# A change to a kernel

A Trainium2 kernel in raw Bass. Each change is traced through the code before it is run; then its result is given, and at the end why.

## The inputs

From the reference program:

~~~python
D_MODEL = 1024
BATCH = 1
SEQ = 512
DEPTH = 1
N_HEADS = 16
HEAD_DIM = 64
N_KV = 4
HPG = N_HEADS // N_KV
ATTN_DIM = N_HEADS * HEAD_DIM
KV_DIM = N_KV * HEAD_DIM
CMP_BLOCK = 32
CMP_STRIDE = 16
CMP_HIDDEN = 256
SEL_BLOCK = 64
N_SEL = 16
WINDOW = 512
Q_BLOCK = 128
FORCE_BONUS = 1e4
LRU_WIDTH = 1024
LRU_BLOCKS = 16
LRU_BW = LRU_WIDTH // LRU_BLOCKS
CONV_W = 4
LRU_C = 8.0
D_FF = -(-8 * D_MODEL // 768) * 256
IN_DIM = ATTN_DIM + 6 * KV_DIM + 3 * N_HEADS + 2 * LRU_WIDTH + 2 * D_MODEL
EPS = 1e-6
DEPTH_2 = 2
GRID_W = 64
ROPE_THETA = 10000.0
NEG_INF = -1e30
N_GROUPS = 4
GROUP_WIDTH = D_MODEL // N_GROUPS
MIX_WIDTH = N_GROUPS * GROUP_WIDTH
D_FF_2 = 256 * ((8 * D_MODEL // 3 + 255) // 256)
NA_HEAD_DIM = 64
NA_HEADS = GROUP_WIDTH // NA_HEAD_DIM
NA_KH = 8
NA_KW = 16
MLA_HEADS = 4
MLA_V = GROUP_WIDTH // MLA_HEADS
MLA_NOPE = 64
MLA_ROPE = 32
MLA_Q_RANK = D_MODEL // 4
MLA_KV_RANK = D_MODEL // 8
DIFF_HEADS = 4
DIFF_V = GROUP_WIDTH // DIFF_HEADS
def setup_inputs(seed=0):
    out = dict(first_inputs(seed))
    for name, value in second_inputs(seed + 1).items():
        if name != "x":
            out[name + "_2"] = value
    return out
def setup_inputs(seed=0):
    import zlib
    import numpy as np
    out = dict(_drawn_inputs(seed))
    spreads = {}
    factors = {'norm1_g': 4.44,
     'q_norm_g': 8.0,
     'k_norm_g': 8.0,
     'cmp_pos_k': 8.0,
     'cmp_b1_k': 8.0,
     'cmp_b2_k': 8.0,
     'cmp_b1_v': 6.263,
     'cmp_b2_v': 3.48,
     'lru_ba': 8.0,
     'lru_bi': 8.0,
     'norm2_g': 3.509,
     'na_q_norm_2': 4.889,
     'na_k_norm_2': 4.862,
     'mla_q_lat_norm_2': 4.467,
     'mla_q_norm_2': 5.121,
     'mla_k_norm_2': 4.423,
     'diff_q_norm_2': 5.297,
     'diff_k_norm_2': 7.058,
     'diff_subln_2': 2.979,
     'gqa_q_norm_2': 6.218,
     'gqa_k_norm_2': 5.61,
     'ffn2_norm_2': 2.892,
     't5_bias_2': 3.555,
     'na_rpb_2': 4.652}
    for name, (base, spread) in spreads.items():
        noise = np.random.default_rng([zlib.crc32(name.encode()), seed]).standard_normal(out[name].shape)
        drawn = base * np.exp(spread * noise) if base else spread * noise
        out[name] = __import__('jax').numpy.asarray(drawn.astype(out[name].dtype))
    for name, factor in factors.items():
        out[name] = (out[name] * factor).astype(out[name].dtype)
    return out
~~~

## The kernel

This version passes the check below. Parts that the changes do not touch are left out, as marked.

~~~python
from contextlib import ExitStack
import math
import numpy as np
import concourse.bass as bass
from concourse import mybir
F32 = mybir.dt.float32
F32R = mybir.dt.float32r
ACT = mybir.ActivationFunctionType
ALU = mybir.AluOpType
AX = mybir.AxisListType
P = 128
T = 512
TB = T // P
D = 1024
KC = D // P
F = 2816
FC = F // P
EPS = 1e-6
RING = 4
AHEAD = 3
UNIT = KC * P
NH, NG, HPG, HD = 16, 4, 4, 64
ATT = NH * HD
KV = NG * HD
CMP_L, CMP_S, CMP_H = 32, 16, 256
# ... lines 26 to 34 left out
LAYERS = 2
# ... lines 36 to 43 left out
MD = MN + MR
BUCKETS, MAXDIST = 32, 128
# ... lines 46 to 48 left out
        self.sem, self.total, self.base = sem, 0, 0
    def up(self, times=1, by=1):
        self.total += times * by
        return self.sem, by
    def at(self, n):
        return self.sem, n + self.base
    def all(self):
        return self.sem, self.total
# ... lines 57 to 59 left out
    rows, at = {}, [0, 0]
    def add(t, name, n):
        rows[name] = (t, at[t])
# ... lines 63 to 100 left out
        for i, (rows, h0) in enumerate(chunks):
# ... lines 102 to 232 left out
        for loads in ([len(entry)] if isinstance(entry, list) else [1] * (2 * FC)):
# ... lines 234 to 237 left out
def load_weights(k, upto):
# ... lines 239 to 269 left out
def act_splits(k, act, n):
    while k.act_next <= min(n, k.units - 1):
        act_split(k, act, k.act_next)
        k.act_next += 1
def dve_splits(k, dve, n):
    while k.dve_next <= min(n, k.units - 1):
        dve_split(k, dve, k.dve_next)
        k.dve_next += 1
# ... lines 278 to 286 left out
        last = mm(out, whi, lo(kc), start=False, stop=stop and kc == kcs - 1)
    return last
def first_unit(k, pe, first):
    sem, total = first
# ... lines 291 to 294 left out
def handover(k, pe_waits=True):
# ... lines 296 to 300 left out
    def _(pe):
        pe.drain().then_inc(k.pe_finished.sem, 1)
        for other in ("scalar", "vector", "gpsimd") if pe_waits else ():
            pe.wait_ge(done[other], n)
    @k.block.scalar
    def _(act):
        act.drain().then_inc(k.act_finished.sem, 1)
        for other in ("tensor", "vector", "gpsimd"):
            act.wait_ge(done[other], n)
    @k.block.vector
    def _(dve):
        dve.drain().then_inc(k.dve_finished.sem, 1)
        for other in ("tensor", "scalar", "gpsimd"):
            dve.wait_ge(done[other], n)
    @k.block.gpsimd
    def _(pool):
        pool.drain().then_inc(k.pool_finished.sem, 1)
        for other in ("tensor", "scalar", "vector"):
            pool.wait_ge(done[other], n)
    stage(k)
def update(k, make, write, written, gain, units=0, close=None):
# ... lines 322 to 326 left out
    def _(pe):
        for j in range(KC):
            make(pe, j)
    squares, summed = k.sq_used.at(KC - 1), k.ssum_done.up()
    def sum_squares(pe):
        pe.wait_ge(*squares)
        nc.tensor.matmul(ssum[:, :], k.ones[:, :], k.sq[:, 0, :], start=True, stop=True).then_inc(*summed)
        if close:
            pe.wait_ge(*gained)
            nc.tensor.matmul(k.bank[5][:, :], k.ones[:, :], close[1][:, 0, :], start=True, stop=True)\
                .then_inc(*k.close_link.up())
    k.sum_squares, gained = sum_squares, k.gsq_used.at(KC - 1)
# ... lines 339 to 400 left out
def add_product(k, hi, lo, kcs, scale, ready):
    nc, n0, c0, per = k.nc, k.unit, k.chunk, len(kcs)
    sem, total = ready.all()
    def make(pe, j):
# ... lines 405 to 407 left out
        at = 0
# ... lines 409 to 415 left out
    def write(dve, j):
        dve.wait_ge(k.units_done.sem, n0 + (j + 1) * per)
        nc.vector.scalar_tensor_tensor(out=k.xT[:, j, :], in0=k.bank[(c0 + j) % 4][:, :], scalar=scale,
                                       in1=k.xT[:, j, :], op0=ALU.mult, op1=ALU.add).then_inc(k.acc_read.sem, 1)
    k.chunk += KC
    return make, write, lambda j: (k.acc_read.sem, c0 + j + 1)
def ffn(k, scale, gain, closed=None, close=None, out=None):
    nc = k.nc
    stage(k)
    with ExitStack() as mem:
        def sb(name, shape, dt=F32):
            return mem.enter_context(nc.sbuf_tensor(k.name(name), shape, dt))
        uhi, ulo = sb("uhi", [P, FC, T], F32R), sb("ulo", [P, FC, T], F32R)
        gate, up, th = sb("gate", [P, 2, T]), sb("up", [P, 2, T]), sb("th", [P, 2, T])
        n0, c0, loops = k.unit, k.chunk, FC // 2
        bank = [k.bank[(c0 + u) % 4] for u in range(4)]
# ... lines 432 to 462 left out
        def _(dve):
# ... lines 464 to 488 left out
            if closed is not None:
                root = k.sq[:, 1, :]
                dve.wait_ge(*k.close_root.all())
                nc.vector.reciprocal(root, root).then_inc(*k.close_root.up())
                dve.wait_ge(*k.close_root.all())
                for j in range(KC):
                    nc.vector.scalar_tensor_tensor(out=k.xT[:, j, :], in0=k.xT[:, j, :], scalar=closed[:, j:j + 1],
                                                   in1=root, op0=ALU.mult, op1=ALU.mult).then_inc(*k.x_new.up())
                dve.wait_ge(*k.x_new.all())
# ... lines 498 to 505 left out
        handover(k, pe_waits=False)
def project(k, chunks, into, heads, norms=None):
# ... lines 508 to 511 left out
    bank = lambda c: k.bank[(c0 + c) % 4]
# ... lines 513 to 521 left out
    def _(pe):
        inputs = first_unit(k, pe, k.h_lo.all())
        for c in range(n + 1):
            if c < n:
                rows = chunks[c]["rows"]
                pe.wait_ge(k.lo_split.sem, n0 + c + 1)
                if c0 + c >= 4:
                    pe.wait_ge(k.acc_read.sem, c0 + c - 3)
                products(k, bank(c)[0:rows, :], (n0 + c) % RING, KC, rows, 0, lambda j: k.hhi[:, j, :],
# ... lines 531 to 536 stand in the diff
                if i == 0:
                    pe.wait_ge(*k.stage_ready)
                pe.wait_ge(*k.sq_ready.at(i + 1))
                nc.tensor.matmul(k.bank[4][0:heads, :], into[0:rows, chunks[c - 1]["norm"], :], k.sq[0:rows, i % 2, :],
                                 start=i == 0, stop=i == len(normed) - 1).then_inc(*k.sq_used.up())
# ... lines 542 to 555 left out
    def _(act):
        for c in range(n + 1):
            act_splits(k, act, n0 + min(c, n - 1) + AHEAD)
            if c < n:
                ch = chunks[c]
                if "norm" in ch:
                    i = normed.index(c)
                    act.wait_ge(k.acc_read.sem, c0 + c + 1)
                    if i >= 2:
                        act.wait_ge(*k.sq_used.at(i - 1))
                    nc.scalar.activation(k.sq[0:ch["rows"], i % 2, :], ch["dest"], ACT.Square)\
                        .then_inc(*k.sq_ready.up())
                if "blocks" in ch:
                    for h, (both, hi, _) in enumerate(ch["blocks"]):
                        act.wait_ge(*k.both_ready.at(2 * blocked.index(c) + h + 1))
                        nc.scalar.copy(hi, both).then_inc(*k.dup_hi.up())
# ... lines 572 to 578 left out
            if c == scaled:
                act.wait_ge(*k.sq_used.at(len(normed)))
                nc.scalar.activation(rn[0:heads, :], k.bank[4][0:heads, :], ACT.Sqrt, bias=k.eps[0:heads, 0:1])\
                    .then_inc(*k.std_ready.up())
                act.wait_ge(*k.rn_ready.at(1))
                nc.scalar.copy(rhi[0:heads, :], rn[0:heads, :]).then_inc(*k.rn_split.up())
            for i in beside(c):
                if "reorder" in items[i]:
                    act.wait_ge(*k.xn_done.at(i + 1))
                    nc.scalar.copy(*items[i]["reorder"]).then_inc(*k.reordered.up())
    @k.block.vector
    def _(dve):
        dve.wait_ge(*k.rinv_ready.all())
# ... lines 592 to 605 left out
        def low(c):
            for h, (both, hi, lo) in enumerate(chunks[c]["blocks"]):
                dve.wait_ge(*k.dup_hi.at(2 * blocked.index(c) + h + 1))
                nc.vector.tensor_tensor(lo, both, hi.bitcast(F32), ALU.subtract).then_inc(*k.dup_lo.up())
        for c in range(n + 1):
            dve_splits(k, dve, n0 + min(c, n - 1) + AHEAD)
            if c < n:
# ... lines 613 to 615 left out
                if c in turned and turned.index(c) >= 2:
                    dve.wait_ge(k.tiles_turned.sem, int(turn_end[turned.index(c) - 1]))
# ... lines 618 to 623 stand in the diff
                add_positions(c)
            if c == scaled:
                dve.wait_ge(*k.std_ready.at(1))
                nc.vector.reciprocal(rn[0:heads, :], rn[0:heads, :]).then_inc(*k.rn_ready.up())
                dve.wait_ge(*k.rn_split.at(1))
                nc.vector.tensor_tensor(rlo[0:heads, :], rn[0:heads, :], rhi[0:heads, :].bitcast(F32), ALU.subtract)\
                    .then_inc(*k.rn_ready.up())
            for i in beside(c):
                dve.wait_ge(*k.spread_done.at(i + 1))
                nc.vector.scalar_tensor_tensor(out=items[i]["out"], in0=items[i]["src"], scalar=items[i]["gain"],
                                               in1=k.bank[5 - i % 2][:, :], op0=ALU.mult, op1=ALU.mult)\
# ... lines 635 to 640 stand in the diff
        last = k.nc.tensor.matmul(k.bank[5 - i % 2][0:item["rows"], :], back[0:heads, item["norm"], 0:item["rows"]],
                                  part[0:heads, :], start=part is rhi, stop=part is rlo)
    last.then_inc(*k.spread_done.up())
def turn_tiles(k, pe, chunk):
    for b in range(0, len(chunk["turn"]), 4):
# ... lines 646 to 649 left out
        for e, src in enumerate(chunk["turn"][b:b + 4]):
            rows = chunk["turn_rows"]
            last = k.nc.tensor.transpose(k.bank[6 + j % 2][:, e * P:e * P + rows[1] - rows[0]], src,
                                         k.ident[rows[0]:rows[1], rows[0]:rows[1]])
        last.then_inc(k.tiles_turned.sem, 1)
def copy_tiles(k, act, chunk):
    for b in range(0, len(chunk["turn"]), 4):
# ... lines 657 to 660 left out
        src = k.bank[6 + j % 2][:, :].rearrange("p (e c) -> p e c", e=4)[:, :, 0:width]
        if "heads" in chunk:
            src = src.rearrange("p e (h d) -> p e h d", h=chunk["heads"])
        k.nc.scalar.copy(chunk["tiles"][:, b:b + 4], src).then_inc(k.tiles_copied.sem, 1)
def head_scales(k, rn, rhi, rlo, heads):
# ... lines 666 to 668 left out
    def _(act):
        act.wait_ge(*used)
        nc.scalar.activation(rn[0:heads, :], k.bank[4][0:heads, :], ACT.Sqrt, bias=k.eps[0:heads, 0:1])\
            .then_inc(*k.std_ready.up())
    ready = k.std_ready.all()
    @k.block.vector
    def _(dve):
        dve.wait_ge(*ready)
        nc.vector.reciprocal(rn[0:heads, :], rn[0:heads, :]).then_inc(*k.rn_ready.up())
    inverted = k.rn_ready.all()
    @k.block.scalar
    def _(act):
        act.wait_ge(*inverted)
        nc.scalar.copy(rhi[0:heads, :], rn[0:heads, :]).then_inc(*k.rn_split.up())
    high = k.rn_split.all()
    @k.block.vector
    def _(dve):
        dve.wait_ge(*high)
        nc.vector.tensor_tensor(rlo[0:heads, :], rn[0:heads, :], rhi[0:heads, :].bitcast(F32), ALU.subtract)\
            .then_inc(*k.rn_ready.up())
# ... lines 689 to 710 left out
                nc.tensor.matmul(k.bank[7][0:it["rows"], :], it["rope"][0][0:it["rows"], 0:it["rows"]],
                                 tmp[0:it["rows"], r % 2, :], start=True, stop=True).then_inc(*k.rot_done.up())
    @k.block.scalar
    def _(act):
        for i in range(n):
            it = items[i]
            if "split" in it:
                act.wait_ge(*k.xn_done.at(i + 1))
                nc.scalar.copy(it["split"][0], it["out"]).then_inc(*k.lat_hi.up())
# ... lines 720 to 743 left out
                last = nc.vector.scalar_tensor_tensor(out=part, in0=it["src"][a:b], scalar=it["gain"][a:b],
                                                      in1=k.bank[5 - i % 2][a:b, :], op0=ALU.mult, op1=ALU.mult)
# ... lines 746 to 756 left out
    def _(pool):
        for r, i in enumerate(ropes):
            rows = items[i]["rows"]
            pool.wait_ge(*k.xn_done.at(i + 1))
            if r >= 1:
                pool.wait_ge(*k.rope_out.at(r))
            nc.gpsimd.tensor_tensor(tmp[0:rows, 3, :], tmp[0:rows, r % 2, :], items[i]["rope"][1][0:rows, :], ALU.mult)\
                .then_inc(*k.rope_cos.up())
def attention(k, groups, mem, builds=(), bias_ready=None, ready=None, splits=None):
    nc = k.nc
    stage(k)
    sb = lambda name, shape: mem.enter_context(nc.sbuf_tensor(k.name(name), shape, F32))
    prob, probT = sb("prob", [P, 2, T]), sb("probT", [P, 3, T])
    low, scale = sb("low", [P, 8]), sb("scale", [P, 4, TB])
# ... lines 771 to 839 left out
    def _(dve):
        def finish(g):
            r = scale[:, g % 4, :]
            dve.wait_ge(*k.pv_done.at(TB * (g + 1)))
            nc.vector.reciprocal(r, mixed(g)[:, :, HD]).then_inc(*k.scale_ready.up())
# ... lines 845 to 857 left out
        for t in range(n + late):
            if t < n:
# ... lines 860 to 862 left out
                col, bias = low[:, t % 8:t % 8 + 1], steps[t]["bias"]
# ... lines 864 to 879 left out
    def _(pool):
        for a, g in enumerate(adds):
            pool.wait_ge(*k.o_read.at(g + 1))
            if a >= 1:
                pool.wait_ge(*k.o_added.at(a))
            out = groups[g]["out"]
            nc.gpsimd.tensor_tensor(out, out, part[:, a % 2, :].rearrange("p (t d) -> p t d", t=TB), ALU.add)\
                .then_inc(*k.o_added.up())
def gelu_steps(k, z, zz, act_ready, dve_ready, z_ready):
    nc = k.nc
    def on_act(act, use):
        act.wait_ge(*z_ready(use))
        nc.scalar.activation(zz(use), z(use), ACT.Square).then_inc(*act_ready.up())
    def on_act_tanh(act, use):
        act.wait_ge(*dve_ready.at(2 * use + 2))
        nc.scalar.activation(zz(use), zz(use), ACT.Tanh, scale=math.sqrt(2.0 / math.pi)).then_inc(*act_ready.up())
# ... lines 896 to 900 left out
    def on_dve_end(dve, use, link):
        dve.wait_ge(*act_ready.at(2 * use + 2))
        nc.vector.tensor_scalar(zz(use), zz(use), 0.5, 0.5, ALU.mult, ALU.add).then_inc(*link.up())
# ... lines 904 to 958 stand in the diff
def first_block(k, w):
    nc = k.nc
    with ExitStack() as block_mem:
        def sb(name, shape, dt=F32, mem=block_mem, side=None):
            return mem.enter_context(nc.sbuf_tensor(k.name(name), shape, dt, side=side))
        with ExitStack() as att_mem:
            def asb(name, shape, dt=F32):
                return sb(name, shape, dt, att_mem)
            kT = asb("kT", [P, 4, T])
            vals = [asb(f"vals{b}", [P, TB, NG, HD + 1]) for b in range(2)]
            gates = asb("gates", [P, TB, 3 * NH])
            kcmp, vcmp = asb("kcmp", [P, NG, 32]), asb("vcmp", [P, NG, HPG * HD])
            otok = asb("otok", [P, TB, ATT])
            q_mem = att_mem.enter_context(ExitStack())
            with ExitStack() as scale_mem:
                ssb = lambda name, shape, dt=F32: sb(name, shape, dt, scale_mem, "right")
                back = ssb("back1", [NORM1_HEADS, 12, P], F32R)
# ... lines 976 to 984 stand in the diff
                        compress(k, w, mem, dhi, dlo, kcmp, vcmp, gates)
                        handover(k)
                q = sb("q", [P, NH, T], F32, q_mem)
                cmp_mem = ExitStack()
                bias, mask = sb("cmpbias", [P, TB, NH * 32], F32, cmp_mem), sb("cmpmask", [P, TB, 32], F32, cmp_mem)
                @k.block.gpsimd
                def _(pool):
                    pool.dma_start(bias[:, :, :], k.consts["cmpbias"]).then_inc(*k.stage_landed.up(by=16))
                    pool.dma_start(mask[:, :, :], k.consts["cmpmask"]).then_inc(*k.stage_landed.up(by=16))
                first_norms(k, otok, q, kT, back, scales)
                handover(k)
            with cmp_mem as mem:
                compressed_attention(k, mem, q, kcmp, vcmp, gates, otok, bias, mask)
# ... lines 998 to 1010 left out
def first_projection(k, mem, otok, kT, vals, gates, dhi, dlo, back, scales):
    nc = k.nc
    sb = lambda name, shape: mem.enter_context(nc.sbuf_tensor(k.name(name), shape, F32))
    into, tmp, both = sb("into1", [P, 12, NORM1_HEADS]), sb("proj", [P, 2, T]), sb("both", [P, 2, CMP_S, 32])
    @k.block.gpsimd
    def _(pool):
        for b in range(2):
            pool.memset(vals[b][:, :, :, HD], 1.0).then_inc(*k.q_zero.up())
        pool.dma_start(into[:, :, :], k.consts["into1"]).then_inc(*k.stage_landed.up(by=16))
        pool.dma_start(back[:, :, :], k.consts["back1"].bitcast(F32R)).then_inc(*k.stage_landed.up(by=16))
# ... lines 1021 to 1023 left out
    def _(dve):
        for b in range(2):
            for e in range(2):
                nc.vector.tensor_copy(swapped[64 * e:64 * e + 64, b, :], pos[b][64 - 64 * e:P - 64 * e, 0:16])\
                    .then_inc(*k.small_ready.up())
        dve.wait_ge(*k.small_ready.all())
# ... lines 1030 to 1036 left out
        chunks.append(dict(rows=P, dest=raw_queries(otok, c), norm=c))
# ... lines 1038 to 1043 left out
    chunks.append(dict(rows=3 * NH, dest=tmp[0:3 * NH, 0, :], turn_rows=(0, 3 * NH),
                       turn=[tmp[0:3 * NH, 0, i * P:(i + 1) * P] for i in range(TB)], tiles=gates[:, :, :]))
    project(k, chunks, into, NORM1_HEADS)
    head_scales(k, *scales, NORM1_HEADS)
def first_norms(k, otok, q, kT, back, scales):
    nc = k.nc
    gain = k.std[:, 0:1]
    @k.block.gpsimd
    def _(pool):
        for c in range(0, NH, HPG):
            r = 64 * (1 - c // HPG % 2)
            pool.memset(q[r:r + HD, c:c + HPG, :], 0.0).then_inc(*k.q_zero.up())
    @k.block.vector
    def _(dve):
        nc.vector.tensor_scalar(gain, vector(k, "q_norm_g")[:, 0:1], -HD ** -0.5, None, ALU.mult)\
            .then_inc(*k.small_ready.up())
        dve.wait_ge(*k.small_ready.all())
# ... lines 1061 to 1063 left out
        items.append(dict(norm=c, rows=P, src=raw_queries(otok, c), out=None, parts=halves, gain=gain))
    items += [dict(norm=KC + c, rows=P, src=kT[:, c, :], out=kT[:, c, :],
                   gain=vector(k, "k_norm_g", 1 + c // 2)[:, 0:1]) for c in range(4)]
    normalize(k, items, back, *scales[1:], NORM1_HEADS)
def causal_attention(k, mem, q, kT, vals, gates, otok):
    nc = k.nc
    sb = lambda name, shape: mem.enter_context(nc.sbuf_tensor(k.name(name), shape, F32))
    dist, bias = sb("dist", [P, T]), sb("bias", [P, 2, T])
    @k.block.gpsimd
    def _(pool):
        pool.dma_start(dist[:, :], k.consts["dist"]).then_inc(*k.stage_landed.up(by=16))
        pool.wait_ge(*k.stage_landed.all())
# ... lines 1076 to 1092 left out
    def _(pe):
        for c in range(KC):
            if c >= 4:
                pe.wait_ge(*k.side_lo.at(c - 3))
            for b in range(TB):
                last = nc.tensor.transpose(k.bank[c % 4][:, b * P:(b + 1) * P], tok[:, b, c * P:(c + 1) * P],
                                           k.ident[:, :])
            last.then_inc(*k.side_turned.up())
    @k.block.scalar
    def _(act):
        for c in range(KC):
            act.wait_ge(*k.side_turned.at(c + 1))
            nc.scalar.copy(hi[:, c, :], k.bank[c % 4][:, :]).then_inc(*k.side_hi.up())
    @k.block.vector
    def _(dve):
        for c in range(KC):
            dve.wait_ge(*k.side_hi.at(c + 1))
            nc.vector.tensor_tensor(lo[:, c, :], k.bank[c % 4][:, :], hi[:, c, :].bitcast(F32), ALU.subtract)\
                .then_inc(*k.side_lo.up())
def spread(ap, n, at=None):
# ... lines 1113 to 1117 left out
    sb = lambda name, shape, dt=F32: mem.enter_context(nc.sbuf_tensor(k.name(name), shape, dt))
# ... lines 1119 to 1239 left out
    sb = lambda name, shape: mem.enter_context(nc.sbuf_tensor(k.name(name), shape, F32))
# ... lines 1241 to 1318 left out
def recurrence(k, w, lhi, llo):
    nc = k.nc
    with ExitStack() as mem:
        sb = lambda name, shape, dt=F32: mem.enter_context(nc.sbuf_tensor(k.name(name), shape, dt))
# ... lines 1323 to 1326 left out
        half, sp, e = sb("half", [P, 2, KC]), sb("sp", [P, 7, KC]), sb("sse", [P, KC])
        lam, cw, cb = vector(k, "lru_lambda"), vector(k, "conv_w"), vector(k, "conv_b")
        n0, c0 = k.unit, k.chunk
        bank = lambda c, e: k.bank[(c0 + 2 * c + e) % 4]
        @k.block.gpsimd
        def _(pool):
            pool.memset(wg[:, :, :, :], 0.0).then_inc(*k.wg_zero.up())
            pool.wait_ge(*k.wg_zero.all())
            for g, name in enumerate(("lru_wa", "lru_wi")):
                src = w[name][0].rearrange("(c h) i j -> h i c j", h=2)
                for h in range(2):
                    pool.dma_start(wg[64 * h:64 * h + 64, g, :, 64 * h:64 * h + 64], src[h])\
                        .then_inc(*k.stage_landed.up(by=16))
# ... lines 1340 to 1471 left out
        sb = lambda name, shape, dt=F32: mem.enter_context(nc.sbuf_tensor(k.name(name), shape, dt))
# ... lines 1473 to 1475 left out
        bank = lambda e: k.bank[(c0 + e) % 4]
        @k.block.tensor
        def _(pe):
            for j in range(KC):
                for e, (hi, lo) in enumerate(sides):
                    n = 4 * j + e
                    pe.wait_ge(k.lo_split.sem, n0 + n + 1)
                    pe.wait_ge(k.acc_read.sem, c0 + n - 3)
                    products(k, bank(e)[:, :], (n0 + n) % RING, KC, P, 0, lambda c: hi[:, c, :],
                             lambda c: lo[:, c, :]).then_inc(k.units_done.sem, 1)
# ... lines 1486 to 1520 left out
        handover(k, pe_waits=False)
def mix(k, w, l):
    nc = k.nc
    stage(k)
    with ExitStack() as out_mem:
        def sb(name, shape, dt=F32, mem=out_mem, side=None):
            return mem.enter_context(nc.sbuf_tensor(k.name(name), shape, dt, side=side))
        with ExitStack() as qk, ExitStack() as kr_mem:
# ... lines 1529 to 1533 left out
            lam, gain = qsb("lam", [P, P + 8]), qsb("gain", [P, 4])
            with ExitStack() as mem:
# ... lines 1536 to 1554 left out
                def _(dve):
                    for i, (name, dim) in enumerate((("na_q_norm_2", 64), ("diff_q_norm_2", 32), ("gqa_q_norm_2", 64),
                                                     ("mla_q_norm_2", MD))):
                        nc.vector.tensor_scalar(gain[:, i:i + 1], vector(k, name, l)[:, 0:1], -float(dim) ** -0.5, None,
                                                ALU.mult).then_inc(*k.small_ready.up())
                    dve.wait_ge(*k.small_ready.all())
# ... lines 1561 to 1597 left out
                with ExitStack() as tm:
# ... lines 1599 to 1601 left out
                    items = [dict(norm=11 + c, rows=P, src=raw[:, 6 + c, :], out=raw[:, 6 + c, :],
                                  gain=vector(k, *lat[c])[:, 0:1], split=(k.hhi[:, c, :], k.hlo[:, c, :]))
# ... lines 1604 to 1624 left out
        handover(k, pe_waits=False)
def mixers(k, mem, l, near, latent, diff, shared, parted, lam, ytok):
    nc = k.nc
    (qA, kA, vA), (qB, kB, vB), (qC, kC, vC), (qD, kD, vD) = near, latent, diff, shared
    bias = mem.enter_context(nc.sbuf_tensor(k.name("nabias"), [P, 4, 3, 256], F32))
    t5, wide, mask = bias_views(k, ytok)
# ... lines 1631 to 1650 left out
    def _(pool):
        pool.wait_ge(*loaded)
        for h in range(4):
            for o in range(3):
                nc.gpsimd.tensor_tensor(bias[:, h, o, :].rearrange("p (r j) -> p r j", j=32),
                                        wide[:, h, :, 16 - 8 * o:48 - 8 * o],
                                        mask[:, o, :].rearrange("p (r j) -> p r j", j=32), ALU.add)\
                    .then_inc(*k.na_ready.up())
# ... lines 1659 to 1661 left out
    def _(pool):
        pool.wait_ge(*na_ready)
        for s in range(2):
            pool.wait_ge(*k.qk_done.at(ends[2 + s]))
            if s:
                pool.wait_ge(*k.slot_zeroed.at(s))
            r = 64 * (1 - s)
            pool.memset(k.hhi[r:r + 64, 4 * s:4 * s + 4, :].bitcast(F32), 0.0).then_inc(*k.slot_zeroed.up())
        pool.wait_ge(*k.slot_zeroed.at(2))
# ... lines 1671 to 1735 left out
        groups.append(dict(steps=[dict(pairs=[(q[:, u * P:(u + 1) * P], key) for q, key in
                                              ((qhi, khi), (qhi, klo), (qlo, khi))], width=T, bias=None,
                                       values=[vB[:, t, h, :] for t in range(TB)]) for u in range(TB)],
                           out=ytok[:, :, GW + h * 64:GW + h * 64 + 64], add=False, factor=None))
    for h in range(4):
        heads = []
        for u in range(TB):
# ... lines 1743 to 1745 left out
            heads.append(dict(pairs=three(slice(u * P, (u + 1) * P), *slot[h % 2][0:2], keys), width=256,
                              bias=bias[:, h, {0: 0, 3: 2}.get(cb, 1), :],
                              values=[vA[:, 2 * cb + e, h, :] for e in range(2)]))
        groups.append(dict(steps=heads, out=ytok[:, :, h * 64:h * 64 + 64], add=False, factor=None))
# ... lines 1750 to 1756 left out
    for h in range(4):
        for m in range(2):
            q, key = slot[h % 2][2 * m:2 * m + 2]
            groups.append(dict(steps=[dict(pairs=[(q[:, u * P:(u + 1) * P], key)], width=T,
                                           bias=t5[:, h, u * P:u * P + T],
# ... lines 1762 to 1764 left out
    attention(k, groups, mem, bias_ready=(4 * TB, na_ready), ready=ready, splits=splits)
# ... lines 1766 to 1771 left out
    def _(dve):
        for i in range(2):
            a, b = lam[:, 64 * i:64 * i + 32], lam[:, 64 * i + 32:64 * i + 64]
            nc.vector.tensor_tensor_reduce(out=a, in0=a, in1=b, scale=1.0, scalar=0.0, op0=ALU.mult, op1=ALU.add,
                                           accum_out=s(i)).then_inc(*k.lam_dot.up())
    dots = k.lam_dot.all()
    @k.block.scalar
    def _(act):
        act.wait_ge(*dots)
        nc.scalar.activation(s(2, 2), s(0, 2), ACT.Exp).then_inc(*k.lam_exp.up())
    done = k.lam_exp.all()
    @k.block.vector
    def _(dve):
        dve.wait_ge(*done)
        nc.vector.tensor_tensor(s(4), s(3), s(2), ALU.subtract).then_inc(*k.lam_dot.up())
        dve.wait_ge(*k.lam_dot.all())
        nc.vector.tensor_scalar(s(5), s(4), -lambda_init(l), None, ALU.add)
# ... lines 1789 to 1791 left out
def load_biases(k, pool, l):
    r = lambda a: a.bitcast(F32R)
    t5 = k.hlo[:, 0:7, :].rearrange("p c t -> p (c t)").rearrange("p (h t) -> p h t", h=4)
# ... lines 1795 to 1798 left out
def latent_heads(k, w, l, kr, qB, kB, vB, gain):
    nc = k.nc
    with ExitStack() as mem:
        sb = lambda name, shape, dt=F32: mem.enter_context(nc.sbuf_tensor(k.name(name), shape, dt))
        qraw, vt, sq = sb("qraw", [P, 4, T]), sb("vt", [P, 4, T]), k.sq
# ... lines 1804 to 1808 left out
        bank = lambda c: k.bank[(c0 + c) % 4]
        heads = [qraw[0:MD, h, :] for h in range(4)] + [kB[0:MD, h, :] for h in range(4)]
        @k.block.gpsimd
        def _(pool):
            pool.dma_start(into[:, :, :], k.consts["intom"]).then_inc(*k.stage_landed.up(by=16))
            pool.dma_start(back[:, :, :], k.consts["backm"].bitcast(F32R)).then_inc(*k.stage_landed.up(by=16))
            for tile, name in ((cos, "mlacos"), (sin, "mlasin"), (rot, "mlarot")):
                pool.dma_start(tile[:, :], k.consts[name]).then_inc(*k.stage_landed.up(by=16))
        k.stage_ready = k.stage_landed.all()
        @k.block.gpsimd
        def _(pool):
            pool.wait_ge(*k.stage_ready)
            load_biases(k, pool, l)
# ... lines 1822 to 1872 left out
        items += [dict(norm=4 + h, rows=MD, src=kB[0:MD, h, :], out=kB[0:MD, h, :],
                       gain=vector(k, "mla_k_norm_2", l)[0:MD, 0:1], rope=rope) for h in range(4)]
        normalize(k, items, back, *scales[1:], 8, tmp)
        @k.block.gpsimd
        def _(pool):
            pool.wait_ge(*k.stage_landed.all())
        handover(k)
def group_norms(k, l, ytok, yhi, ylo):
    nc = k.nc
    stage(k)
    with ExitStack() as mem:
        sb = lambda name, shape: mem.enter_context(nc.sbuf_tensor(k.name(name), shape, F32))
        sq, ms, yf = sb("ysq", [P, 2, D]), sb("yms", [P, TB, 8]), sb("yf", [P, 2, T])
# ... lines 1886 to 1946 left out
def finish(k, make, write, written, gain, tiles, out):
# ... lines 1948 to 1952 left out
    bank = lambda j: k.bank[5 + j % 3][:, :]
# ... lines 1954 to 1989 left out
    def _(act):
# ... lines 1991 to 2003 left out
        for j in (6, 7):
            act.wait_ge(*k.x_turned.at(j + 1))
            for b in range(TB):
                last = nc.scalar.activation(tiles[j][:, b * P:(b + 1) * P], bank(j)[:, b * P:(b + 1) * P], ACT.Identity,
                                            scale=root[:, b:b + 1])
            last.then_inc(*k.out_act.up())
            act.wait_ge(*k.out_act.at(j - 5))
            act.dma_start(columns(out, j), blocks(tiles[j])).then_inc(k.x_stored, 16)
    @k.block.vector
    def _(dve):
        def turned(j):
            dve.wait_ge(*k.x_turned.at(j + 1))
# ... lines 2016 to 2021 left out
        dve.wait_ge(*k.std_ready.at(1))
        nc.vector.reciprocal(root[:, :], root[:, :]).then_inc(*k.root_ready.up())
# ... lines 2024 to 2029 left out
    def _(sp):
        for j in (0, 4, 1, 2, 5, 3):
            sp.wait_ge(*(k.out_dve.at(j + 1) if j < 4 else k.out_pool.at(j - 3)))
            sp.dma_start(columns(out, j), blocks(tiles[j])).then_inc(k.x_stored, 16)
        sp.wait_ge(k.x_stored, 16 * KC)
# ... lines 2035 to 2046 left out
def build(nc, w, consts, out):
    with ExitStack() as ctx:
        sb = lambda n, shape, dt=F32: ctx.enter_context(nc.sbuf_tensor(n, shape, dt))
        sem = lambda n: ctx.enter_context(nc.semaphore(n))
        k = Kernel()
        k.nc, k.consts = nc, consts
        k.signals = [Signal(sem(n)) for n in SIGNALS]
        (k.hi_split, k.lo_split, k.units_done, k.acc_read, k.pe_finished, k.act_finished, k.dve_finished,
         k.pool_finished, k.x_new, k.x_turned, k.x_copied, k.h_hi, k.h_lo, k.sq_ready, k.sq_used, k.ssum_done, k.std_ready,
         k.rinv_ready, k.tanh_ready, k.silu_ready, k.u_ready, k.u_hi, k.u_lo, k.vec_zeroed, k.vec_turned, k.vec_ready,
         k.t5_done, k.t5_ready, k.stage_landed, k.both_ready, k.dup_hi, k.dup_lo, k.gathered, k.tiles_turned, k.tiles_copied,
         k.rn_ready, k.rn_split, k.xn_done, k.spread_done, k.rope_cos, k.rot_done, k.rope_sin, k.rope_out, k.reordered, k.lat_hi,
         k.lat_lo, k.lat_done, k.kr_copied, k.small_ready, k.q_zero, k.na_ready, k.qk_done, k.exp_done, k.p_turned, k.pt_copied, k.pv_done,
# ... lines 2060 to 2064 left out
         k.merge_tanh, k.merge_sum, k.parted, k.part_hi, k.latent_split, k.offsets_landed, k.slot_zeroed, k.padded, k.keys_split, k.y_sq, k.y_sums, k.y_ms, k.y_root, k.y_link, k.y_normed, k.yf_ready, k.lam_dot,
         k.lam_exp) = k.signals
        def signal(n):
# ... lines 2068 to 2073 stand in the diff
        k.unit = k.chunk = k.act_next = k.dve_next = k.phase = k.turns = k.copies = k.names = 0
        def name(n):
            k.names += 1
            return f"{n}_{k.names}"
# ... lines 2078 to 2085 stand in the diff
        k.raw = sb("raw", [P, RING, UNIT])
        k.whi, k.wlo = sb("whi", [P, RING, UNIT], F32R), sb("wlo", [P, RING, UNIT], F32R)
        k.rinv, k.std, k.sq = sb("rinv", [P, T]), sb("std", [P, T]), sb("sq", [P, 2, T])
        k.ident, k.ones, k.mean64 = sb("ident", [P, P]), sb("ones", [P, P]), sb("mean64", [P, P])
        k.vec, k.eps = sb("vec", [P, 2, P]), sb("eps", [P, 1])
        k.root, both = sb("root", [P, TB]), sb("both_gains", [P, KC])
        k.t5_dram, k.na_dram = nc.dram_tensor("t5_by_distance", [4, 1024], F32).ap(), \
            nc.dram_tensor("na_by_offset", [LAYERS * 60 + 1, 64], F32).ap()
# ... lines 2094 to 2109 stand in the diff
        def _(dve):
            nc.vector.tensor_tensor(both[:, :], vector(k, "final_norm_2")[:, 0:KC],
                                    vector(k, "ffn1_norm_2", KC)[:, 0:KC], ALU.mult).then_inc(*k.small_ready.up())
        ffn(k, 0.5, vector(k, "mix_norm_2"))
        mix(k, w, 0)
        ffn(k, 0.5, both, close=vector(k, "final_norm_2"))
# ... lines 2116 to 2128 stand in the diff
        flat = src.rearrange(" ".join("abcd"[:len(src.shape)]) + " -> (" + " ".join("abcd"[:len(src.shape)]) + ")")
        total = flat.shape[0]
        if n in REPEATED:
            size = REPEATED[n]
            rows = total // size
            loads.append((k.vecrows[at:at + rows, t, :].rearrange("r (a b) -> r a b", b=size),
                          bass.AP(src.tensor, src.offset, [[size, rows], [0, P // size], [1, size]])))
        elif n in PARTIAL:
            size = PARTIAL[n]
            rows = total // size
            loads.append((k.vecrows[at:at + rows, t, 0:size], bass.AP(src.tensor, src.offset, [[size, rows], [1, size]])))
# ... lines 2140 to 2171 stand in the diff
mla_q_lat_norm_2 mla_w_uq_2 mla_kv_lat_norm_2 mla_w_ukv_2 mla_q_norm_2 mla_k_norm_2 mla_beta_2 diff_q_norm_2
diff_k_norm_2 diff_lambda_2 diff_subln_2 gqa_q_norm_2 gqa_k_norm_2 gqa_beta_2 w_out_2 ffn2_norm_2 ffn2_w_gate_2
ffn2_w_up_2 ffn2_w_down_2 final_norm_2 t5_bias_2""".split()
def kernel(**inputs):
# ... lines 2176 to 2180 left out
    arrays, w, consts = {}, {}, {}
    for group, values in ((w, {n: inputs[n] for n in _INS}), (consts, constants())):
        for name, value in values.items():
# ... lines 2184 to 2186 left out
            group[name] = nc.dram_tensor(dram, a.shape, _mybir.dt.from_np(a.dtype), kind="ExternalInput").ap()
# ... lines 2188 to 2191 left out
~~~

## The check

Each version is built for the chip and then run in the instruction-level simulator with its race detector on. The run must end, and the outputs must be finite and agree with the reference within bounds. A version can fail by a data race, a semaphore race, a deadlock, NaN or inf, wrong values, a read of memory that it has not written, or a refusal by the build. The simulator fills memory that was never written with NaN and refuses most reads of bytes that still belong to an earlier tile. The race detector takes semaphore waits and drains, with what follows from them, as order. Queue order serves between TensorE's matmuls and transposes, except in the row-tile case below; on another engine it does not order a compute instruction's write after an earlier compute instruction's read, whatever the distance. It also counts as data races, when nothing orders them, two engines on one PSUM bank and 32-partition quadrant, reads included; two matmuls from different row tiles of one tiling mode into one bank and quadrant; and two Pool instructions in which different Q7 cores both read or both write the same 16 partitions, the cores being counted from each operand's start partition. A wait on an engine's compute instruction covers its earlier compute instructions. Most reads of SBUF or PSUM bytes last written under another tensor's name are refused, padding included.

## Change 1, to the kernel above

~~~diff
--- before.py
+++ after.py
@@ -531,6 +531,8 @@
                          lambda j: k.hlo[:, j, :], before=None if c else inputs).then_inc(k.units_done.sem, 1)
             if c == 0 and k.sum_squares:
                 k.sum_squares(pe)
+            if c in k.pe_behind:
+                k.pe_behind[c](pe)
             if c - 1 in normed:
                 i = normed.index(c - 1)
                 rows = chunks[c - 1]["rows"]
@@ -618,6 +620,8 @@
                 dve.wait_ge(k.units_done.sem, n0 + c + 1)
                 nc.vector.tensor_tensor(chunks[c]["dest"], bank(c)[0:rows, :], k.rinv[0:rows, :], ALU.mult)\
                     .then_inc(k.acc_read.sem, 1)
+            if c in k.dve_behind:
+                k.dve_behind[c](dve)
             if c - 1 in blocked:
                 low(c - 1)
             if c in blocked:
@@ -635,6 +639,7 @@
                     .then_inc(*k.xn_done.up())
     k.unit += n
     k.chunk += n
+    k.pe_behind, k.dve_behind = {}, {}
     k.sum_squares = None
 def spread_scale(k, item, i, back, rhi, rlo, heads):
     for part in (rhi, rlo):
@@ -904,55 +909,133 @@
         dve.wait_ge(*link.all())
         return nc.vector.tensor_tensor(zz(use), zz(use), z(use), ALU.mult)
     return on_act, on_act_tanh, on_dve, on_dve_end
-def load_x(k, xtok):
+def load_x(k, w, xtok, start):
     nc = k.nc
     plan_landings(k, k.plan)
+    rows, gain = start
+    group = lambda i: slice(2 * i * P, 2 * (i + 1) * P)
+    @k.block.vector
+    def _(dve):
+        nc.vector.memset(k.eps[:, :], EPS)
+        nc.vector.memset(k.vecrows[:, :, :], 0.0).then_inc(*k.vec_zeroed.up())
+        nc.vector.memset(k.rpbpad[:, :], 0.0).then_inc(*k.small_ready.up())
+    @k.block.scalar
+    def _(act):
+        act.dma_start(k.ident[:, :], k.consts["ident"]).then_inc(*k.start_landed.up(by=16))
+        act.dma_start(rows[:, :], bass.AP(w["norm1_g"].tensor, w["norm1_g"].offset, [[P, KC], [1, P]]))\
+            .then_inc(*k.start_landed.up(by=16))
+        act.dma_start(k.ones[:, :], k.consts["ones"]).then_inc(*k.ones_landed.up(by=16))
+    def load_group(i):
+        @k.block.sync
+        def _(sp):
+            sp.dma_start(xtok[:, :, group(i)], w["x"][0].rearrange("(b p) c -> p b c", p=P)[:, :, group(i)])\
+                .then_inc(k.x_landed[i], 16)
+    for i in range(TB):
+        load_group(i)
+        if i == 1:
+            load_weights(k, 1)
+    load_weights(k, RING)
     @k.block.tensor
     def _(pe):
+        pe.wait_ge(*k.start_landed.all())
+        nc.tensor.transpose(k.bank[0][:, 0:KC], rows[:, :], k.ident[0:KC, 0:KC]).then_inc(*k.gain_turned.up())
+        for j in range(KC):
+            if j % 2 == 0:
+                pe.wait_ge(k.x_landed[j // 2], 16)
+            if j >= 4:
+                pe.wait_ge(*k.h_lo.at(j - 3))
+                pe.wait_ge(*k.x_new.at(j - 3))
+            for b in range(TB):
+                last = nc.tensor.transpose(k.bank[4 + j % 4][:, b * P:(b + 1) * P], xtok[:, b, j * P:(j + 1) * P],
+                                           k.ident[:, :])
+            last.then_inc(*k.x_turned.up())
+    @k.block.scalar
+    def _(act):
+        act.wait_ge(*k.gain_ready.at(1))
+        for j in range(KC):
+            act.wait_ge(*k.x_turned.at(j + 1))
+            nc.scalar.activation(k.hhi[:, j, :], k.bank[4 + j % 4][:, :], ACT.Identity, scale=gain[:, j:j + 1])\
+                .then_inc(*k.h_hi.up())
+            if j % 2:
+                nc.scalar.copy(k.xT[:, j, :], k.bank[4 + j % 4][:, :]).then_inc(*k.x_new.up())
+            if j == 3:
+                act_splits(k, act, 0)
+        act_splits(k, act, AHEAD - 1)
+        for j in range(KC):
+            act.wait_ge(*k.x_new.at(j + 1))
+            if j >= 2:
+                act.wait_ge(*k.sq_used.at(j - 1))
+            nc.scalar.activation(k.sq[:, min(j, 1), :], k.xT[:, j, :], ACT.Square).then_inc(*k.sq_ready.up())
+        act.wait_ge(*k.ssum_done.at(1))
+        nc.scalar.activation(k.std[:, :], k.bank[4][:, :], ACT.Sqrt, bias=k.eps[:, 0:1], scale=1.0 / D)\
+            .then_inc(*k.std_ready.up())
+    @k.block.vector
+    def _(dve):
+        dve.wait_ge(*k.gain_turned.at(1))
+        nc.vector.tensor_copy(gain[:, :], k.bank[0][:, 0:KC]).then_inc(*k.gain_ready.up())
+        dve.wait_ge(*k.gain_ready.at(1))
+        for j in range(KC):
+            dve.wait_ge(*k.x_turned.at(j + 1))
+            if j % 2 == 0:
+                if j:
+                    dve.wait_ge(*k.x_new.at(j))
+                nc.vector.tensor_copy(k.xT[:, j, :], k.bank[4 + j % 4][:, :]).then_inc(*k.x_new.up())
+            dve.wait_ge(*k.h_hi.at(j + 1))
+            nc.vector.scalar_tensor_tensor(out=k.hlo[:, j, :], in0=k.bank[4 + j % 4][:, :], scalar=gain[:, j:j + 1],
+                                           in1=k.hhi[:, j, :].bitcast(F32), op0=ALU.mult, op1=ALU.subtract)\
+                .then_inc(*k.h_lo.up())
+            if j == 3:
+                dve_splits(k, dve, 0)
+        dve_splits(k, dve, AHEAD - 1)
+        for j in range(1, KC):
+            dve.wait_ge(*k.sq_ready.at(j + 1))
+            if j >= 2:
+                dve.wait_ge(*k.sq_used.at(j - 1))
+            nc.vector.tensor_tensor(k.sq[:, 0, :], k.sq[:, 0, :], k.sq[:, 1, :], ALU.add).then_inc(*k.sq_used.up())
+    squares, summed = k.sq_used.at(KC - 1), k.ssum_done.up()
+    def sum_squares(pe):
+        pe.wait_ge(*squares)
+        pe.wait_ge(k.ones_landed.sem, 16)
+        nc.tensor.matmul(k.bank[4][:, :], k.ones[:, :], k.sq[:, 0, :], start=True, stop=True).then_inc(*summed)
+    k.sum_squares = sum_squares
+def turn_tables(k):
+    nc = k.nc
+    def vectors(pe):
         pe.wait_ge(k.vec_landed, k.vec_loads)
         pe.wait_ge(k.vec_zeroed.sem, 1)
         for t in range(2):
             nc.tensor.transpose(k.bank[6 + t][:, 0:P], k.vecrows[:, t, :], k.ident[:, :])\
                 .then_inc(*k.vec_turned.up())
+    def t5(pe):
         for e in range(2):
-            nc.tensor.matmul(k.bank[4 + e][0:4, :], k.t5[0:BUCKETS, :], k.onehot[0:BUCKETS, e * T:(e + 1) * T],
+            nc.tensor.matmul(k.bank[5 + e][0:4, :], k.t5[0:BUCKETS, :], k.onehot[0:BUCKETS, e * T:(e + 1) * T],
                              start=True, stop=True).then_inc(*k.t5_done.up())
+    def t5_rows(dve):
+        for e in range(2):
+            dve.wait_ge(k.t5_done.sem, e + 1)
+            nc.vector.tensor_scalar(k.t5row[0:4, e * T:(e + 1) * T], k.bank[5 + e][0:4, :], -1.0, None, ALU.mult)\
+                .then_inc(*k.t5_ready.up())
+    k.pe_behind = {1: k.sum_squares, 2: vectors, 4: t5}
+    k.dve_behind = {6: t5_rows}
+    k.sum_squares = None
     @k.block.vector
     def _(dve):
+        dve.wait_ge(*k.std_ready.all())
+        nc.vector.reciprocal(k.rinv[:, :], k.std[:, :]).then_inc(*k.rinv_ready.up())
+        dve.wait_ge(k.vec_landed, k.vec_loads)
+        dve.wait_ge(*k.small_ready.at(1))
+        nc.vector.tensor_scalar(k.rpbpad[0:LAYERS * 60, 16:47], k.rpb[:, :], -1.0, None, ALU.mult)\
+            .then_inc(*k.small_ready.up())
         for t in range(2):
             dve.wait_ge(*k.vec_turned.at(t + 1))
             nc.vector.tensor_copy(k.vec[:, t, :], k.bank[6 + t][:, 0:P]).then_inc(*k.vec_ready.up())
-        for e in range(2):
-            dve.wait_ge(*k.t5_done.at(e + 1))
-            nc.vector.tensor_scalar(k.t5row[0:4, e * T:(e + 1) * T], k.bank[4 + e][0:4, :], -1.0, None, ALU.mult)\
-                .then_inc(*k.t5_ready.up())
-    t5_ready = k.t5_ready.all()
-    handover(k)
+        dve.wait_ge(*k.vec_ready.at(2))
     @k.block.gpsimd
     def _(pool):
-        pool.wait_ge(*t5_ready)
+        pool.wait_ge(*k.small_ready.at(2))
+        pool.dma_start(k.na_dram, k.rpbpad[:, :]).then_inc(k.tables_out, 16)
+        pool.wait_ge(k.t5_ready.sem, 2)
         pool.dma_start(k.t5_dram, k.t5row[0:4, :]).then_inc(k.tables_out, 16)
-    def make(pe, j):
-        if j == 0:
-            pe.wait_ge(k.x_landed, 16 * TB)
-        if j >= 4:
-            pe.wait_ge(*k.x_new.at(j - 3))
-        for b in range(TB):
-            last = nc.tensor.transpose(k.bank[j % 4][:, b * P:(b + 1) * P], xtok[:, b, j * P:(j + 1) * P],
-                                       k.ident[:, :])
-        last.then_inc(*k.x_turned.up())
-    def write(dve, j):
-        dve.wait_ge(*k.x_turned.at(j + 1))
-        nc.vector.tensor_copy(k.xT[:, j, :], k.bank[j % 4][:, :]).then_inc(*k.x_new.up())
-    update(k, make, write, lambda j: k.x_new.at(j + 1), vector(k, "norm1_g"))
-    @k.block.tensor
-    def _(pe):
-        k.sum_squares(pe)
-    k.sum_squares = None
-    @k.block.gpsimd
-    def _(pool):
-        pool.wait_ge(k.tables_out, 32)
-    handover(k)
 def vector(k, name, row=0):
     t, at = k.rows[name]
     return k.vec[:, t, at + row:P]
@@ -976,9 +1059,21 @@
                 scales = ssb("rn1", [NORM1_HEADS, T]), ssb("rhi1", [NORM1_HEADS, T], F32R), \
                     ssb("rlo1", [NORM1_HEADS, T], F32R)
                 with ExitStack() as dup_mem:
-                    dhi = [sb(f"dhi{b}", [P, CMP_S, 32, NG], F32R, dup_mem) for b in range(2)]
-                    dlo = [sb(f"dlo{b}", [P, CMP_S, 32, NG], F32R, dup_mem) for b in range(2)]
+                    dhi, dlo = [], []
+                    for b in range(2):
+                        if b:
+                            with ExitStack() as x_mem:
+                                xtok = sb("xtok", [P, TB, D], F32, x_mem)
+                        dhi.append(sb(f"dhi{b}", [P, CMP_S, 32, NG], F32R, dup_mem))
+                        dlo.append(sb(f"dlo{b}", [P, CMP_S, 32, NG], F32R, dup_mem))
                     with ExitStack() as mem:
+                        small = lambda name, shape: sb(name, shape, F32, mem)
+                        k.vecrows, k.t5 = small("vecrows", [P, 2, P]), small("t5", [BUCKETS, 4])
+                        k.onehot, k.t5row = small("onehot", [BUCKETS, 1024]), small("t5row", [4, 1024])
+                        k.rpb, k.rpbpad = small("rpb", [LAYERS * 60, 31]), small("rpbpad", [LAYERS * 60 + 1, 64])
+                        load_x(k, w, xtok, (small("gainrows", [KC, P]), small("gain1", [P, KC])))
+                        load_tables(k, w)
+                        turn_tables(k)
                         first_projection(k, mem, otok, kT, vals, gates, dhi, dlo, back, scales)
                         handover(k)
                     with ExitStack() as mem:
@@ -2068,6 +2163,8 @@
             k.signals.append(Signal(sem(n)))
             return k.signals[-1]
         k.into_landed = signal("into_landed")
+        k.start_landed, k.ones_landed = signal("start_landed"), signal("ones_landed")
+        k.gain_turned, k.gain_ready = signal("gain_turned"), signal("gain_ready")
         k.close_link, k.close_var, k.close_root = (signal(n) for n in ("close_link", "close_var", "close_root"))
         k.gsq_ready, k.gsq_used, k.root_ready = (signal(n) for n in ("gsq_ready", "gsq_used", "root_ready"))
         k.out_dve, k.out_act, k.out_pool = (signal(n) for n in ("out_dve", "out_act", "out_pool"))
@@ -2078,8 +2175,8 @@
         k.name = name
         k.raw_landed = [sem(f"raw_landed{i}") for i in range(RING)]
         k.stacked, k.slot_loads = [sem(f"stacked{i}") for i in range(2)], [0, 0]
-        k.x_landed, k.vec_landed, k.tables_out, k.x_stored = (sem(n) for n in ("x_landed", "vec_landed", "tables_out",
-                                                                               "x_stored"))
+        k.x_landed = [sem(f"x_landed{i}") for i in range(TB)]
+        k.vec_landed, k.tables_out, k.x_stored = (sem(n) for n in ("vec_landed", "tables_out", "x_stored"))
         k.bank = [ctx.enter_context(nc.psum_tensor(f"bank{i}", [P, T], F32)) for i in range(8)]
         k.xT = sb("xT", [P, KC, T])
         k.hhi, k.hlo = sb("hhi", [P, KC, T], F32R), sb("hlo", [P, KC, T], F32R)
@@ -2094,16 +2191,7 @@
         k.block = ctx.enter_context(nc.Block())
         k.plan = plan_weights(k, w)
         k.rows, _ = vector_rows()
-        with ExitStack() as mem:
-            k.vecrows = mem.enter_context(nc.sbuf_tensor("vecrows", [P, 2, P], F32))
-            k.t5 = mem.enter_context(nc.sbuf_tensor("t5", [BUCKETS, 4], F32))
-            k.onehot = mem.enter_context(nc.sbuf_tensor("onehot", [BUCKETS, 1024], F32))
-            k.t5row = mem.enter_context(nc.sbuf_tensor("t5row", [4, 1024], F32))
-            rpb = mem.enter_context(nc.sbuf_tensor("rpb", [LAYERS * 60, 31], F32))
-            pad = mem.enter_context(nc.sbuf_tensor("rpbpad", [LAYERS * 60 + 1, 64], F32))
-            xtok = mem.enter_context(nc.sbuf_tensor("xtok", [P, TB, D], F32))
-            load_tables(k, w, rpb, pad, xtok)
-            load_x(k, xtok)
+        k.pe_behind, k.dve_behind = {}, {}
         first_block(k, w)
         ffn(k, 1.0, vector(k, "ffn1_norm_2"))
         @k.block.vector
@@ -2116,13 +2204,8 @@
         ffn(k, 0.5, vector(k, "mix_norm_2", KC), closed=vector(k, "final_norm_2"))
         mix(k, w, 1)
         ffn(k, 0.5, None, close=vector(k, "final_norm_2", KC), out=out)
-def load_tables(k, w, rpb, pad, xtok):
-    nc = k.nc
-    @k.block.vector
-    def _(dve):
-        nc.vector.memset(k.vecrows[:, :, :], 0.0).then_inc(*k.vec_zeroed.up())
-        nc.vector.memset(pad[:, :], 0.0).then_inc(*k.small_ready.up())
-        nc.vector.memset(k.eps[:, :], EPS)
+def load_tables(k, w):
+    nc = k.nc
     loads = []
     for n, (t, at) in k.rows.items():
         src = w[n]
@@ -2140,32 +2223,16 @@
         else:
             rows = total // P
             loads.append((k.vecrows[at:at + rows, t, :], bass.AP(src.tensor, src.offset, [[P, rows], [1, P]])))
-    for tile, n in ((k.ident, "ident"), (k.ones, "ones"), (k.mean64, "mean64"), (k.onehot, "onehot")):
+    for tile, n in ((k.mean64, "mean64"), (k.onehot, "onehot")):
         loads.append((tile[:, :], k.consts[n]))
     loads.append((k.t5[:, :], w["t5_bias_2"]))
-    loads.append((rpb[:, :], w["na_rpb_2"].rearrange("l h a b -> (l h a) b")))
+    loads.append((k.rpb[:, :], w["na_rpb_2"].rearrange("l h a b -> (l h a) b")))
     k.vec_loads = 16 * len(loads)
-    @k.block.scalar
-    def _(act):
-        act.wait_ge(*k.vec_zeroed.at(1))
-        for dst, src in loads[0::2]:
-            act.dma_start(dst, src).then_inc(k.vec_landed, 16)
     @k.block.sync
     def _(sp):
-        for b in range(TB):
-            sp.dma_start(xtok[:, b, :], w["x"][0, b * P:(b + 1) * P, :]).then_inc(k.x_landed, 16)
         sp.wait_ge(*k.vec_zeroed.at(1))
-        for dst, src in loads[1::2]:
+        for dst, src in loads:
             sp.dma_start(dst, src).then_inc(k.vec_landed, 16)
-    @k.block.vector
-    def _(dve):
-        dve.wait_ge(k.vec_landed, k.vec_loads)
-        dve.wait_ge(*k.small_ready.at(1))
-        nc.vector.tensor_scalar(pad[0:LAYERS * 60, 16:47], rpb[:, :], -1.0, None, ALU.mult).then_inc(*k.small_ready.up())
-    @k.block.gpsimd
-    def _(pool):
-        pool.wait_ge(*k.small_ready.at(2))
-        pool.dma_start(k.na_dram, pad[:, :]).then_inc(k.tables_out, 16)
 _INS = """x norm1_g w_in q_norm_g k_norm_g cmp_pos_k cmp_w1_k cmp_b1_k cmp_w2_k cmp_b2_k cmp_pos_v cmp_w1_v cmp_b1_v
 cmp_w2_v cmp_b2_v conv_w conv_b lru_wa lru_ba lru_wi lru_bi lru_lambda w_o_attn w_o_lru w_out norm2_g w_gate w_up w_down
 ffn1_norm_2 ffn1_w_gate_2 ffn1_w_up_2 ffn1_w_down_2 mix_norm_2 w_in_2 na_q_norm_2 na_k_norm_2 na_rpb_2 na_beta_2
~~~

### Trace

1. The diff, hunk by hunk.
   - `project`, PE loop: runs `k.pe_behind[c](pe)` after the products of chunk c and before the norm step.
   - `project`, DVE loop: runs `k.dve_behind[c](dve)` after the evacuation of chunk c. Both dicts are emptied at the end.
   - `load_x`: x arrives in four column groups on `x_landed[i]`. `gain` goes through bank 0 and x through banks 4 to 7. `hhi`, `hlo`, `xT` and `sq` are filled without `update`, and both handovers and the `tables_out` wait are gone.
   - `turn_tables`: vector transposes in banks 6 and 7 at c=1+1, t5 matmuls in banks 5 and 6 at c=4, t5 rows on DVE at c=6, and two Pool DMAs.
   - `first_block`: `xtok` lies under `dhi1`/`dlo1`; the small tables are in `mem`.
   - `build`: new semaphores, and the old start-up scope is removed.
   - `load_tables`: all loads go to SP; the DVE and Pool parts moved.

2. `xtok` bytes. `xtok` is 4·1024·4 = 16384 bytes. `dhi1` and `dlo1` are 16·32·4·4 = 8192 bytes each, so they cover it exactly. Could `dhi1` be written while PE still reads `xtok`? The dup copies follow `both_ready`, which follows chunk evacuation, hence `units_done`, which PE raises after its transposes. Reads of `xtok` are of bytes written as `xtok`. Closed.

3. Space, in bytes.
   - Base: `xT` 16384, `hhi`/`hlo` 32768, `raw` 16384, `whi`/`wlo` 32768, `rinv`/`std`/`sq` 8192, three squares 1536, `vec` 1024, `eps`/`root`/`both` 52. Total 109108.
   - Block: `kT` 8192, `vals` 8320, `gates` 768, `kcmp`/`vcmp` 4608, `otok` 16384. Running total 147380.
   - With 24 heads (16 query, 8 key), `back1` is 6144 and the scales are 6144. The dups add 32768, giving 192436.
   - The small tables are 1024+16+4096+4096+124+256+512+32 = 10156, giving 202592.
   - `into1` 1152, `proj` 4096 and `both` 4096 give 211936, against about 212992 (the Trainium skill's SBUF page gives roughly 208 KiB usable).
   - Lines 1021 to 1023 may add a little, and padding is unseen. Tight, and no refusal follows from the printed lines.

4. `x_new` is raised by two engines: DVE for even j, ACT for odd j. Can PE's `x_new.at(j - 3)` be met by the wrong one? At j=5 PE first has `h_lo` at 2, so DVE's copy 0 is counted. DVE's copy 2 itself waits for 2, so the second count is ACT's copy 1. At j=7 `h_lo` at 4 supplies DVE 0 and 2, and the other two counts are ACT 1 and 3 in order. The bank reuse is protected. ACT's squares for j≥2 also wait `sq_used`, which DVE raises only after all its copies. The data is ordered. ACT 3 and DVE 2 are not ordered with each other, so a semaphore complaint about DVE's `x_new.at(2)` is possible but not shown.

5. Bank 4. `sum_squares` runs at c=1. The next writer is the norm matmul, which waits `sq_ready`. That square follows `acc_read`, which follows `rinv`, which follows ACT's Sqrt read of bank 4. Closed if the counters are rebased. `at()` adds `base`, and the handovers that called `stage(k)` are gone. Whether `project` calls it lies in lines 508 to 511, which are left out.

6. DVE start. Its `turn_tables` block waits `vec_turned.at(2)` before any chunk is evacuated, and PE turns the vectors at c=2. Would PE get to c=2? At c=1 it stops at `sq_ready.at(1)` only if chunk 0 has a norm. If chunk 0 is a query, that alone is a cycle. The chunks with `blocks` carry no such step. The order of the first chunks is in left-out lines, so other orders are followed in step 8.

7. Pool order. The stream on Pool, as traced in source order, is:
   - `pool.wait_ge(*k.small_ready.at(2))`, then the `na_dram` DMA;
   - `pool.wait_ge(k.t5_ready.sem, 2)`, then the `t5_dram` DMA;
   - from `first_projection`, the memsets, then `pool.dma_start(into[:, :, :], ...)` and the `back` DMA, both raising `stage_landed`.

   So `into1` cannot be issued before `t5_ready` reaches 2. Who raises that? `t5_rows`, in `k.dve_behind = {6: t5_rows}`. It follows DVE's `dve.wait_ge(k.units_done.sem, n0 + c + 1)` at c=6, which with n0=0 is `units_done` ≥ 7. PE raises the seventh count with the products of chunk 6.
   On PE, the first norm step has `if i == 0: pe.wait_ge(*k.stage_ready)`. It needs `into1`, whose only load is the one above. That step runs at c = normed[0] + 1, after the products of that c. Pool waits for DVE at c=6, DVE for PE's chunk 6, and PE for Pool whenever normed[0] + 1 ≤ 5.

8. Can normed[0] be 5 or more?
   - The first block has 8 query chunks (`norm=c`), 4 key chunks (`norm=KC + c`), 4 value chunks that are turned, the gates chunk appended last, and the compressed keys and values: 2·KV_DIM/128 = 4 chunks with `blocks`.
   - Only those 4 have neither norm nor turn. If they come first, normed[0] is 4. PE at c=4 issues t5, at c=5 issues chunk 5 and then waits on `stage_ready` with `units_done` at 6. DVE at c=6 needs 7. Nothing moves.
   - If queries come first, PE already stops at c=1 (step 6).
   - To escape, a turned value chunk must stand among chunks 0 to 4. Its transposes go to `k.bank[6 + j % 2]`, starting from bank 6, by c=5. The t5 result for e=1 sits in bank 6 from c=4 until DVE reads it at c=6, so this order would collide there instead. The waits of lines 646 to 649 are left out, but DVE's read comes later in its stream.

   The append for the queries stands ahead of the gates with seven hidden lines before it, which fits four `blocks` chunks first.

9. Remaining places. `t5` in banks 5 and 6 follows the vector copies, since PE at c=4 has `acc_read` ≥ 1. Bank 0 is free for chunk 0, because `h_lo.all()` comes after the `gain` copy. `ones_landed` and `start_landed` are waited at their totals. `onehot` and `t5` are covered by PE's `vec_landed` wait at c=2. The writer of each new table precedes its reader.

10. Weighing. The cycle of step 7 involves no timing: with the first norm at chunk 4 or earlier it closes on every schedule. The possible semaphore ambiguity on `x_new` and the unseen `stage` call are weaker and not shown. The forecast is a deadlock among Pool (`t5_ready` ≥ 2), DVE (`units_done` ≥ 7) and PE (`stage_ready`). What is left for a different outcome is the hidden chunk order and the hidden counter bases.

Verdict before the run: it deadlocks (chance of passing: 8 in 100).

### Result

The version failed with a data race.

~~~text
PsumBankConflict: PSUM bank conflict (core 0): Activation READ(bank4) and the earlier DVE READ(bank4) both use PSUM bank 4, partitions 0-31, and nothing orders them: the earlier instruction is DVE instruction #5 and engine Activation is only synchronized with DVE instructions through #4.
Prior Instruction I-189 : DVE TensorCopy wait:S[x_turned]>=1 out=[dt.float32@xT_set:[[4096, 128], [1, 512]]] in=[dt.float32@bank4_set:[[512, 128], [1, 512]]]  update:S[x_new]++1
Current Instruction I-134 : ACT Activation wait:S[x_turned]>=1 out=[dt.float32r@hhi_set:[[4096, 128], [1, 512]]] in=[dt.float32@bank4_set:[[512, 128], [1, 512]], 0, dt.float32@gain1_24_set:[[8, 128], [1, 1]], 0] func=ActivationFunctionType.Identity  update:S[h_hi]++1
~~~

## Trying a fix

ACT's `hhi` activation and DVE's `xT` copy both read bank 4. Each waits only for `x_turned` ≥ 1. DVE #1 to #5 are three memsets, the gain copy and this copy; `gain_ready` synchronizes ACT only through #4. The change's even-j `tensor_copy` in `load_x` sets it off. The same slip stands at odd j: DVE's `hlo` step follows `h_hi`, while ACT's later `xT` copy still reads that bank. The repair must order every read pair: ACT waits for the even copy, and copies odd columns before raising `h_hi`. Existing signals suffice. Step 7's Pool order is a likely second fault, so the `t5_dram` DMA moves behind `first_projection`. The old `tables_out` wait, which the change had removed, returns there as well.

~~~diff
--- before.py
+++ after.py
@@ -955,8 +955,10 @@
         for j in range(KC):
             act.wait_ge(*k.x_turned.at(j + 1))
+            if j % 2:
+                nc.scalar.copy(k.xT[:, j, :], k.bank[4 + j % 4][:, :]).then_inc(*k.x_new.up())
+            else:
+                act.wait_ge(*k.x_new.at(j + 1))
             nc.scalar.activation(k.hhi[:, j, :], k.bank[4 + j % 4][:, :], ACT.Identity, scale=gain[:, j:j + 1])\
                 .then_inc(*k.h_hi.up())
-            if j % 2:
-                nc.scalar.copy(k.xT[:, j, :], k.bank[4 + j % 4][:, :]).then_inc(*k.x_new.up())
             if j == 3:
                 act_splits(k, act, 0)
@@ -1035,6 +1037,4 @@
         pool.wait_ge(*k.small_ready.at(2))
         pool.dma_start(k.na_dram, k.rpbpad[:, :]).then_inc(k.tables_out, 16)
-        pool.wait_ge(k.t5_ready.sem, 2)
-        pool.dma_start(k.t5_dram, k.t5row[0:4, :]).then_inc(k.tables_out, 16)
 def vector(k, name, row=0):
     t, at = k.rows[name]
@@ -1076,4 +1076,9 @@
                         turn_tables(k)
                         first_projection(k, mem, otok, kT, vals, gates, dhi, dlo, back, scales)
+                        @k.block.gpsimd
+                        def _(pool):
+                            pool.wait_ge(k.t5_ready.sem, 2)
+                            pool.dma_start(k.t5_dram, k.t5row[0:4, :]).then_inc(k.tables_out, 16)
+                            pool.wait_ge(k.tables_out, 32)
                         handover(k)
                     with ExitStack() as mem:
~~~

Every column now has its bank reads in one order: DVE copy, ACT, DVE for even j, and ACT copy, ACT, DVE for odd j. The `x_new` counts form one chain across both engines, so no wait can be met early, and no cycle arises. Pool issues `into1` before it waits for t5. No bytes are added. The risk is the hidden chunk order: a norm on chunk 0 would still block PE before the vector transposes, and the hidden counter bases and space stay unseen. Chance of passing: 66 in 100.

The patched version passed the check.

The pass confirms that the reads of banks 4 to 7 are ordered; the patched version was not run on a chip. The patch cures the race, giving up the overlap between ACT's and DVE's reads of a bank. The Pool hunk rested on left-out lines and was not tested alone: neither the deadlock nor the need for the `tables_out` wait is proven. That wait restores one which the change had removed. The forecast's case of a norm on chunk 0 is excluded by the pass.

## Why change 1 failed

The check counts as a data race any accesses by two engines to one PSUM bank and quadrant that nothing orders, reads included. Before the change, the printed reader of `bank[j % 4]` was DVE's copy alone; the rest of `update` is left out.

A chip would be harmed when the reads overlap: the Trainium skill's PSUM page measured ScalarE-read against VectorE-read on one bank and quadrant as `PSUM_COLLISION`, mostly with wrong data.

The trace in hindsight. Step 4 missed the race. It traced `x_new` and wrote "The data is ordered", but never set ACT's activation beside DVE's `tensor_copy`, both behind `x_turned.at(j + 1)`. Its weak point, DVE copy 2 and ACT copy 3 unordered with each other, is gone: in the patched version ACT waits for `x_new.at(3)` at j=2, before its copy 3.

Steps 7 and 8 found a likely second fault, Pool's wait for `t5_ready` ahead of the `into1` load. It depends on the hidden chunk order. The race stopped the first run, and the patched version stores `t5_dram` behind `first_projection`, so no run showed whether that deadlock was real.

Step 6's case of a query as chunk 0 is excluded by the pass, because DVE's `vec_turned` wait and the vector transposes at c=2 are unchanged. Even on the trace's own cycle the reads of bank 4 come earlier, so step 10's forecast of a deadlock was wrong for this run, and the race is not among the failures it weighed.

To carry over. When a change lets two engines access one PSUM bank in the same 32-partition quadrant, list every access, reads included, and require an order between the engines' accesses, by a wait, a drain or what follows from them, since a shared producer semaphore orders neither against the other.
